# A change to a kernel

A Trainium2 kernel in Tile for eight cores. Each change is traced through the code before it is run; then its result is given, and at the end why.

## The inputs

From the reference program:

~~~python
D_MODEL = 1024
BATCH = 1
SEQ = 1024
DEPTH = 1
FOX_HEADS = 8
FOX_DIM = 64
FOX_W = FOX_HEADS * FOX_DIM
DSA_HEADS = 8
DSA_DIM = 64
DSA_W = DSA_HEADS * DSA_DIM
IDX_HEADS = 8
IDX_DIM = 64
TOPK_MAX = 256
D_FF = 2816
QB = 128
ALPHA = (2.0 * DEPTH) ** 0.25
BETA = (8.0 * DEPTH) ** -0.25
LN_EPS = 1e-5
NEG_INF = -1e30
IDX_SCALE = (IDX_HEADS ** -0.5) * (IDX_DIM ** -0.5)
IN_WIDTHS = (FOX_W, FOX_W, FOX_W, FOX_HEADS,
             DSA_W, DSA_W, DSA_W, IDX_HEADS * IDX_DIM, IDX_DIM, IDX_HEADS,
             D_MODEL, D_MODEL)
IN_SCALES = (1.0, 1.0, BETA, 1.0,
             1.0, 1.0, BETA, 1.0, 1.0, 1.0,
             1.0, 1.0)
N_IN = sum(IN_WIDTHS)
kernel_name = "fox_dsa_gated_hybrid_deepnorm"
_drawn_inputs = setup_float32
def setup_float32(seed: int = 0) -> dict:
    key = jax.random.key(0)
    keys = jax.random.split(key, 32)
    f32 = jnp.float32
    def nrm(k, shape, fan_in, scale=1.0):
        return jax.random.normal(k, shape, f32) * (scale * fan_in ** -0.5)
    x = jax.random.normal(keys[0], (BATCH, SEQ, D_MODEL), f32)
    in_keys = jax.random.split(keys[1], len(IN_WIDTHS))
    w_in = jnp.concatenate(
        [nrm(kk, (DEPTH, D_MODEL, w), D_MODEL, s)
         for kk, w, s in zip(in_keys, IN_WIDTHS, IN_SCALES)], axis=-1)
    b_forget = jax.random.uniform(keys[2], (DEPTH, FOX_HEADS), f32, 1.0, 6.0)
    w_branch_a = nrm(keys[3], (DEPTH, FOX_W, D_MODEL), FOX_W)
    w_branch_b = nrm(keys[4], (DEPTH, DSA_W, D_MODEL), DSA_W)
    w_out = nrm(keys[5], (DEPTH, D_MODEL, D_MODEL), D_MODEL, BETA)
    ln1_g = 1.0 + 0.02 * jax.random.normal(keys[6], (DEPTH, D_MODEL), f32)
    ln1_b = 0.02 * jax.random.normal(keys[7], (DEPTH, D_MODEL), f32)
    w_ffn_in = nrm(keys[8], (DEPTH, D_MODEL, 2 * D_FF), D_MODEL, BETA)
    w_ffn_out = nrm(keys[9], (DEPTH, D_FF, D_MODEL), D_FF, BETA)
    ln2_g = 1.0 + 0.02 * jax.random.normal(keys[10], (DEPTH, D_MODEL), f32)
    ln2_b = 0.02 * jax.random.normal(keys[11], (DEPTH, D_MODEL), f32)
    return {"x": x, "w_in": w_in, "b_forget": b_forget,
            "w_branch_a": w_branch_a, "w_branch_b": w_branch_b, "w_out": w_out,
            "ln1_g": ln1_g, "ln1_b": ln1_b,
            "w_ffn_in": w_ffn_in, "w_ffn_out": w_ffn_out,
            "ln2_g": ln2_g, "ln2_b": ln2_b}
def setup_float32(seed=0):
    import zlib
    import numpy as np
    out = dict(_drawn_inputs(seed))
    spreads = {}
    factors = {'ln1_g': 2.732, 'ln1_b': 2.854, 'ln2_g': 2.926, 'ln2_b': 2.83}
    for name, (base, spread) in spreads.items():
        noise = np.random.default_rng([zlib.crc32(name.encode()), seed]).standard_normal(out[name].shape)
        drawn = base * np.exp(spread * noise) if base else spread * noise
        out[name] = __import__('jax').numpy.asarray(drawn.astype(out[name].dtype))
    for name, factor in factors.items():
        out[name] = (out[name] * factor).astype(out[name].dtype)
    return out
def setup_inputs():
    return {k: jnp.asarray(v).astype(jnp.bfloat16) for k, v in setup_float32(0).items()}
~~~

## The kernel

This version passes the check below.

~~~python
import numpy as np
import ml_dtypes
import concourse.tile as tile
import concourse.bass as bass
from concourse import mybir
BF = mybir.dt.bfloat16
F32 = mybir.dt.float32
ACT = mybir.ActivationFunctionType
ALU = mybir.AluOpType
AX = mybir.AxisListType
NEG = -1e30
BIG = 2.0 ** 64
ALPHA = 2.0 ** 0.25
LN_EPS = 1e-5
NTRI = 9
PV_ORDER = (0, 2, 3, 4, 5, 6, 7, 1)
O_FQ, O_FK, O_FV, O_FL = 0, 512, 1024, 1536
O_DQ, O_DK, O_DV = 1544, 2056, 2568
O_IQ, O_IK, O_IW, O_GA = 3080, 3592, 3656, 3664
def input_shard_spec():
    return {}
def _tables():
    bf = ml_dtypes.bfloat16
    i = np.arange(128)
    ident = np.eye(128, dtype=np.float32)
    tri_q = np.where(i[None, :] > i[:, None], NEG, 0.0)
    tri_k = np.where(i[:, None] > i[None, :], NEG, 0.0)
    ones = np.ones((128, 128))
    cbf = np.concatenate([ident, tri_q, np.full((128, 128), NEG), tri_k, 2048.0 * ident], axis=1).astype(bf)
    pow3 = np.broadcast_to(3.0 ** np.arange(NTRI + 1), (128, NTRI + 1))
    cf = np.concatenate([(i[:, None] <= i[None, :]).astype(np.float32), ones, pow3], axis=1).astype(np.float32)
    k = np.arange(1024)
    p = np.arange(128)
    causal = np.zeros((8, 128, 1024), np.float32)
    alibi = np.zeros((8, 2, 1024), np.float32)
    for c in range(8):
        q = 256 * (3 - p // 32) + 32 * c + p % 32
        causal[c] = np.where(k[None, :] > q[:, None], NEG, 0.0)
        slope = 2.0 ** -(c + 1.0)
        alibi[c, 0] = slope * (8 * (k // 8))
        alibi[c, 1] = slope * (k % 8)
    return cbf, cf, causal.astype(bf), alibi.astype(bf)
def kernel(tc, ins, outs):
    nc = tc.nc
    V, S, T, G = nc.vector, nc.scalar, nc.tensor, nc.gpsimd
    GROUP = [list(range(8))]
    cbf_d, cf_d, causal_d, alibi_d = [
        nc.inline_tensor(a, name=n) for a, n in zip(_tables(), ("cbf", "cf", "causal", "alibi"))
    ]
    x, w_in, out = ins["x"][0], ins["w_in"][0], outs[0][0]
    pid = nc.sync.partition_id()
    with (
        tc.tile_pool(name="big", bufs=1) as big,
        tc.tile_pool(name="misc", bufs=1) as misc,
        tc.tile_pool(name="two", bufs=2) as two,
        tc.tile_pool(name="pb", bufs=2, space=bass.MemoryType.PSUM) as pb,
        tc.tile_pool(name="psm", bufs=4, space=bass.MemoryType.PSUM) as psm,
    ):
        A, B, C = 0, 90112, 135168
        xc = big.tile([128, 1024], BF, name="xc", offset=A)
        xcT = big.tile([128, 8, 128], BF, name="xcT", offset=A + 2048)
        junk = big.tile([128, 512], BF, name="junk", offset=A + 4096)
        wA = big.tile([128, 8, 128], BF, name="wA", offset=A + 16384)
        wB = big.tile([128, 8, 128], BF, name="wB", offset=A + 18432)
        wv = big.tile([128, 8, 129], BF, name="wv", offset=A + 20480)
        w_idx = big.tile([128, 8, 584], BF, name="w_idx", offset=A + 22656)
        wdq = big.tile([128, 8, 512], BF, name="wdq", offset=A + 32000)
        wg = big.tile([128, 8, 2048], BF, name="wg", offset=A + 40192)
        PT = big.tile([128, 8, 1024], BF, name="PT", offset=A + 72960)
        xT = big.tile([128, 8, 8, 128], BF, name="xT", offset=B)
        Kd = big.tile([128, 8, 1024], BF, name="Kd", offset=B + 16384)
        Vd = big.tile([128, 8, 8, 65], BF, name="Vd", offset=B + 32768)
        score = big.tile([128, 1024], F32, name="score", offset=C)
        scr = big.tile([128, 1024], F32, name="scr", offset=C + 4096)
        Ac = big.tile([128, 1024], BF, name="Ac", offset=C + 8192)
        Nb = big.tile([128, 1024], BF, name="Nb", offset=C + 10240)
        cb = big.tile([128, 1024], BF, name="cb", offset=C + 12288)
        diw = big.tile([128, 8, 128], BF, name="diw", offset=C + 14336)
        iqT = big.tile([128, 8, 128], BF, name="iqT", offset=C + 16384)
        ikT = big.tile([128, 8, 128], BF, name="ikT", offset=C + 18432)
        dksrc = big.tile([66, 1024], BF, name="dksrc", offset=C + 20480)
        dvsrc = big.tile([128, 8, 65], BF, name="dvsrc", offset=C + 22528)
        Rs = [big.tile([128, 1024], BF, name=f"R{i}", offset=C + 24576 + 2048 * i) for i in range(2)]
        iks = big.tile([64, 128], BF, name="iks", offset=C + 28672)
        def behind(a, b):
            tc.add_manual_dep(a.ins, b.ins.name, mybir.DependencyInfo(mybir.DependencyClass.NoSync, mybir.DependencyReason.DATA), reason="order")
        def after(a, b):
            tc.add_manual_dep(a.ins, b.ins.name, mybir.DependencyInfo(mybir.DependencyClass.Sync, mybir.DependencyReason.DATA), reason="order")
        cbf = misc.tile([128, 640], BF, name="cbf")
        cf = misc.tile([128, 256 + NTRI + 1], F32, name="cf")
        ident, tri_q, _, tri_k, ident2k = [cbf[:, i * 128:(i + 1) * 128] for i in range(5)]
        neg_tri_k = cbf[:, 256:512]
        triU, ones_f, pow3 = cf[:, 0:128], cf[:, 128:256], cf[:, 256:257 + NTRI]
        xr = misc.tile([128, 1024], BF, name="xr")
        def wsl(lo, n):
            return w_in[:, lo:lo + n].rearrange("(k p) c -> p k c", p=128)
        def whead(lo, n=64):
            return w_in[:, bass.ds(pid * 64 + lo, n)].rearrange("(k p) c -> p k c", p=128)
        S.preload_act_table_set("natural_log_exp_and_others")
        dma = nc.sync.dma_start
        V.memset(junk[:], 0.0)
        def warm(n):
            ps = psm.tile([128, 512], F32, name="jk", tag="s")
            for _ in range(n):
                T.matmul(ps[:], junk[:, 0:128], junk[:], start=True, stop=True)
        warm(9)
        xv = x.rearrange("(j c r) d -> j c r d", j=4, c=8)
        S.dma_start(out=cbf[:], in_=cbf_d[:, :])
        S.dma_start(out=w_idx[:, :, 512:584], in_=w_in[:, O_IK:O_IK + 72].rearrange("(k p) c -> p k c", p=128))
        for g in range(4):
            dma(out=xr[32 * g:32 * g + 32, :], in_=xv[3 - g, bass.ds(pid, 1), :, :].rearrange("o r d -> (o r) d"))
        for c0 in (0, 256):
            dma(out=w_idx[:, :, c0:c0 + 256], in_=w_in[:, O_IQ + c0:O_IQ + c0 + 256].rearrange("(k p) c -> p k c", p=128))
        dma(out=xc[:], in_=x[bass.ds(pid * 128, 128), :])
        G.memset(ikT[64:128], 0.0)
        G.memset(iqT[64:128], 0.0)
        flip = [0]
        def evac(out, in_, scale=None):
            flip[0] ^= 1
            if flip[0]:
                if scale is None:
                    V.tensor_copy(out, in_)
                else:
                    V.tensor_scalar(out, in_, scale, None, ALU.mult)
            else:
                S.activation(out, in_, ACT.Copy, scale=1.0 if scale is None else scale)
        def transpose_rows(dst, src, n, scale=None):
            ps = psm.tile([128, n, 128], BF, name="tp", tag="s")
            for k in range(n):
                T.transpose(ps[:, k, :], src[:, k * 128:(k + 1) * 128], ident)
            evac(dst, ps[:], scale)
        xrT = misc.tile([128, 8, 128], BF, name="xrT")
        for h in range(2):
            transpose_rows(xrT[:, 4 * h:4 * h + 4, :], xr[:, 512 * h:512 * h + 512], 4)
        warm(2)
        ps = psm.tile([72, 128], F32, name="ikp", tag="s")
        for k in range(8):
            T.matmul(ps[:], w_idx[:, k, 512:584], xrT[:, k, :], start=k == 0, stop=k == 7)
        V.tensor_copy(iks[:], ps[0:64, :])
        ps = psm.tile([128, 8], F32, name="iwp", tag="s")
        for k in range(8):
            T.matmul(ps[:], xrT[:, k, :], w_idx[:, k, 576:584], start=k == 0, stop=k == 7)
        iw = misc.tile([128, 8], F32, name="iw")
        V.tensor_copy(iw[:], ps[:])
        for h in range(8):
            dgate = V.tensor_scalar(diw[:, h, :], ident, iw[:, h:h + 1], None, ALU.mult)
        iqv = iqT[0:64].rearrange("p (m two) r -> p m two r", two=2)
        for mh in range(2):
            ps = psm.tile([128, 2, 128], F32, name="iqp", tag="s")
            for m in range(2):
                for k in range(8):
                    c0 = (2 * mh + m) * 128
                    T.matmul(ps[:, m, :], w_idx[:, k, c0:c0 + 128], xrT[:, k, :], start=k == 0, stop=k == 7)
            S.copy(iqv[:, 2 * mh:2 * mh + 2, 1, :], ps[64:128])
            V.tensor_copy(iqv[:, 2 * mh:2 * mh + 2, 0, :], ps[0:64])
        transpose_rows(xcT[:], xc[:], 8)
        with tc.collective(replica_groups=GROUP, shared_outs=[ikT[0:64], xT[:]], sems=2) as cc:
            inc = [cc.remote_dma_broadcast_einops(ikT[0:64], iks[:], remote_sem=cc.sems[0], repeat="R p f -> S p R f")]
            trig = cc.last_trigger
            inc.append(cc.remote_dma_broadcast_einops(xT[:].rearrange("p t k f -> p t (k f)"), xcT[:].rearrange("p k f -> p (k f)"),
                                                  remote_sem=cc.sems[1], repeat="R p f -> S p R f"))
            cc.wait_inc(cc.sems[0], inc[0], acquire=[ikT[0:64]])
            cc.wait_inc(cc.sems[1], inc[1], acquire=[xT[:]])
        def late(ap, v):
            behind(G.memset(ap, v), trig)
        Vf = misc.tile([128, 8, 65], BF, name="Vf")
        late(Vf[:, :, 64:65], 2.0)
        late(dvsrc[:, :, 64:65], 2.0)
        Qf = misc.tile([128, 1024], BF, name="Qf", tag="qf")
        Kf = misc.tile([128, 1024], BF, name="Kf", tag="kf")
        late(Qf[64:128, :], 0.0)
        late(Qf[64:66, :], 1.0)
        late(Kf[64:128, :], 0.0)
        late(Kf[96:97, :], 1.0)
        for t in range(4, 8):
            w = 128 - 32 * (t // 2)
            late(PT[:, t, :].rearrange("p (c q) -> p c q", c=8)[:, :, w:96], 0.0)
        Qd = misc.tile([128, 8, 128], BF, name="Qd")
        late(Qd[64:128, :, :], 0.0)
        late(Qd[64:66, :, :], -1.0 / BIG)
        late(Kd[64:128, :, :], 0.0)
        ikv = ikT[:].rearrange("p c (g r) -> p g c r", g=4)[:, ::-1]
        def idx_scores(h):
            out = []
            for n in range(2):
                ps = psm.tile([128, 512], F32, name="ixp", tag="s")
                out.append((ps, T.matmul(ps[:], iqT[:, h, :], ikv[:, 2 * n:2 * n + 2], start=True, stop=True)))
            return out
        acc = pb.tile([128, 1024], F32, name="acc", tag="b")
        isc = {0: idx_scores(0), 1: idx_scores(1)}
        gate = isc[0][0][1]
        for h in range(8):
            R = Rs[h % 2]
            S.activation(R[:, 0:512], isc[h][0][0][:], ACT.Relu)
            lastR = V.tensor_scalar(R[:, 512:1024], isc[h][1][0][:], 0.0, None, ALU.max)
            for n in range(2):
                lastidx = T.matmul(acc[:, n * 512:(n + 1) * 512], diw[:, h, :], R[:, n * 512:(n + 1) * 512], start=h == 0, stop=h == 7)
            if h + 2 < 8:
                isc[h + 2] = idx_scores(h + 2)
        for o, i in ((wA[:, :, 64:128], whead(O_DK)), (wA[:, :, 0:64], whead(O_FK)), (wv[:, :, 0:64], whead(O_FV)), (wv[:, :, 64:128], whead(O_DV)),
                     (wv[:, :, 128:129], w_in[:, bass.ds(pid + O_FL, 1)].rearrange("(k p) c -> p k c", p=128))):
            after(dma(out=o, in_=i), dgate)
        after(dma(out=cb[:], in_=causal_d[bass.ds(pid, 1), :, :].rearrange("o r d -> (o r) d")), gate)
        after(dma(out=cf[:], in_=cf_d[:, :]), gate)
        after(dma(out=dksrc[64:66, :], in_=alibi_d[bass.ds(pid, 1), :, :].rearrange("o r d -> (o r) d")), gate)
        after(dma(out=wB[:], in_=whead(O_FQ, 128)), gate)
        bfor = misc.tile([128, 1], BF, name="bfor")
        after(dma(out=bfor[:], in_=ins["b_forget"][0:1, bass.ds(pid, 1)].to_broadcast([128, 1])), gate)
        after(dma(out=wdq[:], in_=wsl(O_DQ, 512)), gate)
        for i in range(4):
            wgl = dma(out=wg[:, :, i * 512:(i + 1) * 512], in_=wsl(O_GA + i * 512, 512))
            after(wgl, gate)
        hi0 = misc.tile([128, 1], F32, name="hi0")
        nlo = misc.tile([128, 1], F32, name="nlo")
        V.tensor_tensor_reduce(score[:], acc[:], cb[:], 1.0, -3e38, ALU.add, ALU.max, hi0[:])
        V.tensor_tensor_reduce(scr[:], cb[:], acc[:], 1.0, -3e38, ALU.subtract, ALU.max, nlo[:])
        rng = misc.tile([128, 1], F32, name="rng")
        SC = misc.tile([128, NTRI + 1], F32, name="SC")
        NS = misc.tile([128, NTRI + 1], F32, name="NS")
        cnt = misc.tile([128, NTRI + 1], F32, name="cnt")
        sgn = misc.tile([128, NTRI], F32, name="sgn")
        tb = misc.tile([128, NTRI + 1, 2], F32, name="tb")
        cst = misc.tile([128, NTRI, 2], F32, name="cst")
        hh = misc.tile([128, NTRI, 2], F32, name="hh")
        V.tensor_scalar(nlo[:], nlo[:], 0.0, None, ALU.max)
        V.scalar_tensor_tensor(rng[:], hi0[:], 0.0, nlo[:], ALU.max, ALU.add)
        V.tensor_scalar(rng[:], rng[:], 1.0001, 1e-30, ALU.mult, ALU.add)
        V.reciprocal(rng[:], rng[:])
        V.tensor_scalar(SC[:], pow3, rng[:], None, ALU.mult)
        V.scalar_tensor_tensor(rng[:], nlo[:], -1.0, rng[:], ALU.mult, ALU.mult)
        V.tensor_scalar(tb[:, 0, 0:1], rng[:], 1.0 / 3, None, ALU.add)
        V.tensor_scalar(tb[:, 0, 1:2], rng[:], 2.0 / 3, None, ALU.add)
        V.tensor_scalar(NS[:], SC[:], -1.0, None, ALU.mult)
        cmpv = scr[:].bitcast(BF)[:, 0:1024]
        for n in range(NTRI):
            last = n == NTRI - 1
            S.activation(Ac[:], score[:], ACT.Sign, bias=tb[:, n, 1:2], scale=NS[:, n:n + 1], accum_out=sgn[:, n:n + 1])
            V.scalar_tensor_tensor(cmpv, score[:], SC[:, n:n + 1], tb[:, n, 0:1].to_broadcast([128, 1024]),
                                   ALU.mult, ALU.is_ge, cnt[:, n:n + 1])
            for i, o in enumerate((-1.05, 0.05) if last else (-2.0 / 3, -1.0 / 3)):
                G.tensor_scalar(cst[:, n, i:i + 1], tb[:, n, 0:1], 3.0, o, ALU.mult, ALU.add)
            V.scalar_tensor_tensor(hh[:, n, :], sgn[:, n:n + 1].to_broadcast([128, 2]), 512.5, cst[:, n, :], ALU.is_le, ALU.add)
            V.scalar_tensor_tensor(tb[:, n + 1, :], cnt[:, n:n + 1].to_broadcast([128, 2]), 255.5, hh[:, n, :], ALU.is_ge, ALU.add)
        MB = misc.tile([128, 1024], BF, name="MB")
        V.tensor_scalar(Ac[:], score[:], SC[:, NTRI:NTRI + 1], tb[:, NTRI, 0:1], ALU.mult, ALU.is_lt)
        V.scalar_tensor_tensor(Nb[:], score[:], SC[:, NTRI:NTRI + 1], tb[:, NTRI, 1:2].to_broadcast([128, 1024]),
                               ALU.mult, ALU.is_le, cnt[:, NTRI:NTRI + 1])
        def proj_pair(w):
            ps = pb.tile([128, 1024], F32, name="ps", tag="b")
            for n in range(2):
                for k in range(8):
                    behind(T.matmul(ps[:, n * 512:(n + 1) * 512], w[:, k, :], xT[:, 4 * n:4 * n + 4, k, :], start=k == 0, stop=k == 7), lastidx)
            return ps
        fl = misc.tile([128, 8], F32, name="fl")
        for t0, nt in ((0, 3), (3, 3), (6, 2)):
            ps = psm.tile([128, nt, 129], F32, name="vp", tag="s")
            for t in range(nt):
                for k in range(8):
                    behind(T.matmul(ps[:, t, :], xT[:, t0 + t, k, :], wv[:, k, :], start=k == 0, stop=k == 7), lastidx)
            with tc.high_priority():
                V.tensor_copy(fl[:, t0:t0 + nt].unsqueeze(2), ps[:, :, 128:129])
                S.copy(dvsrc[:, t0:t0 + nt, 0:64], ps[:, :, 64:128])
                V.tensor_copy(Vf[:, t0:t0 + nt, 0:64], ps[:, :, 0:64])
        psk = proj_pair(wA)
        S.copy(dksrc[0:64, :], psk[64:128, :])
        with tc.collective(replica_groups=GROUP, shared_outs=[Kd[0:66], Vd[:]], sems=1) as cc:
            (recv,) = cc.sems
            inc = cc.remote_dma_broadcast_einops(Kd[0:66], dksrc[:], remote_sem=recv, repeat="R p f -> S p R f")
            inc += cc.remote_dma_broadcast_einops(
                Vd[:].rearrange("p h t d -> p h (t d)"), dvsrc[:].rearrange("p t d -> p (t d)"),
                remote_sem=recv, repeat="R p f -> S p R f")
            cc.wait_inc(recv, inc, acquire=[Kd[0:66], Vd[:]])
        ps = proj_pair(wB)
        S.activation(Qf[0:64, :], ps[0:64, :], ACT.Copy, scale=0.125)
        with tc.high_priority():
            e = misc.tile([128, 8], F32, name="e")
            r = misc.tile([128, 8], F32, name="r")
            L = misc.tile([128, 8], F32, name="L")
            Lp = misc.tile([128, 2, 8], F32, name="Lp")
            bff = misc.tile([128, 2], F32, name="bff")
            G.tensor_copy(bff[:, 0:1], bfor[:])
            G.tensor_scalar(bff[:, 1:2], bfor[:], -1.0, None, ALU.mult)
            S.activation(e[:], fl[:], ACT.Abs, bias=bff[:, 0:1])
            S.activation(r[:], fl[:], ACT.Relu, bias=bff[:, 1:2], scale=-1.0)
            S.activation(e[:], e[:], ACT.Exp, scale=-1.0)
            lnop = S.activation(e[:], e[:], ACT.Ln, bias=1.0)
            G.tensor_tensor(L[:], r[:], e[:], ALU.add)
            G.memset(Lp[:, 0, 0:1], 0.0)
            G.tensor_copy(Lp[:, 0, 1:8], L[:, 0:7])
            for i, d in enumerate((1, 2, 4)):
                a, b = Lp[:, i % 2], Lp[:, (i + 1) % 2]
                G.tensor_copy(b[:, 0:d], a[:, 0:d])
                G.tensor_tensor(b[:, d:8], a[:, d:8], a[:, 0:8 - d], ALU.add)
            ps = psm.tile([128, 8], F32, name="cps", tag="s")
            T.matmul(ps[:], triU, L[:], start=True, stop=False)
            T.matmul(ps[:], ones_f, Lp[:, 1], start=False, stop=True)
            negc = misc.tile([128, 8], F32, name="negc")
            S.copy(negc[:], ps[:])
            chl = misc.tile([128, 8, 2], BF, name="chl")
            G.tensor_copy(chl[:, :, 0], negc[:])
            G.tensor_tensor(negc[:], negc[:], chl[:, :, 0], ALU.subtract)
            G.tensor_copy(chl[:, :, 1], negc[:])
            G.tensor_tensor(negc[:], negc[:], chl[:, :, 1], ALU.subtract)
            for t in range(8):
                T.matmul(psk[64:66, t * 128:(t + 1) * 128], chl[:, t, :], ident, start=True, stop=True, tile_position=(0, 64))
            S.copy(Kf[0:66, :], psk[0:66, :])
        ps = psm.tile([128, 4, 128], F32, name="dqp", tag="s")
        for m in range(4):
            for k in range(8):
                T.matmul(ps[:, m, :], wdq[:, k, m * 128:(m + 1) * 128], xrT[:, k, :], start=k == 0, stop=k == 7)
        qdv = Qd[0:64].rearrange("p (m two) r -> p m two r", two=2)
        S.activation(qdv[:, :, 0, :], ps[0:64], ACT.Copy, scale=-0.125 / BIG)
        S.activation(qdv[:, :, 1, :], ps[64:128], ACT.Copy, scale=-0.125 / BIG)
        tg = [misc.tile([128, 8, 128], BF, name=f"tg{i}") for i in range(2)]
        nm = misc.tile([128, 8], BF, name="nm")
        def gate_part(q):
            br, mh = q // 2, q % 2
            ps = psm.tile([128, 4, 128], F32, name="gp", tag="s")
            for m in range(4):
                c0 = br * 1024 + mh * 512 + m * 128
                for k in range(8):
                    T.matmul(ps[:, m, :], wg[:, k, c0:c0 + 128], xrT[:, k, :], start=k == 0, stop=k == 7)
            after(S.activation(tg[br][:, 4 * mh:4 * mh + 4, :], ps[:], ACT.Tanh, scale=0.5), lnop)
        def fox_max(i):
            n = (i + 1) * 128
            ps = pb.tile([128, 1024], F32, name="ps", tag="b") if n > 512 else psm.tile([128, 512], F32, name="ps5", tag="s")
            for lo in range(0, n, 512):
                hi = min(n, lo + 512)
                T.matmul(ps[:, lo:hi], Qf[:, i * 128:n], Kf[:, lo:hi], start=True, stop=hi < n)
            T.matmul(ps[:, n - 128:n], ident, tri_q, start=False, stop=True)
            V.reduce_max(nm[:, i:i + 1], ps[:, 0:n], axis=AX.X, negate=True)
        for i in range(8):
            fox_max(i)
            if 2 <= i < 6:
                gate_part(i - 2)
        ps = pb.tile([128, 1024], F32, name="ps", tag="b")
        for i in range(8):
            T.matmul(ps[96:97, i * 128:(i + 1) * 128], nm[:, i:i + 1], ident, start=True, stop=True, tile_position=(0, 96))
        S.copy(Qf[96:97, :], ps[96:97, :])
        V.tensor_tensor_scan(scr[:], Ac[:], Nb[:], cnt[:, NTRI:NTRI + 1], ALU.add, ALU.subtract)
        lev = pb.tile([128, 1024], F32, name="lev", tag="b")
        for n in range(2):
            sl = slice(n * 512, (n + 1) * 512)
            T.matmul(lev[:, sl], ident2k, Ac[:, sl], start=True, stop=False)
            T.matmul(lev[:, sl], ident2k, Nb[:, sl], start=False, stop=True)
        tk = V.scalar_tensor_tensor(MB[:], scr[:], 1280.5, lev[:], ALU.add, ALU.is_le)
        def dsa_scores(h):
            ps = pb.tile([128, 1024], F32, name="ps", tag="b")
            for n in range(2):
                T.matmul(ps[:, n * 512:(n + 1) * 512], Qd[:, h, :], Kd[:, h, n * 512:(n + 1) * 512], start=True, stop=True)
            return ps
        def fox_probs(t):
            q0 = 256 * (t // 2)
            if t < 4:
                ps, b0 = pb.tile([128, 1024], F32, name="ps", tag="b"), 0
            else:
                ps, b0 = psm.tile([128, 512], F32, name="ps5", tag="s"), 512
            for lo, hi in ((q0, 512), (max(512, q0), 1024)):
                if lo >= hi:
                    continue
                diag = lo <= t * 128 < hi
                T.matmul(ps[:, lo - b0:hi - b0], Kf[:, t * 128:(t + 1) * 128], Qf[:, lo:hi], start=True, stop=not diag)
                if diag and t % 2:
                    T.matmul(ps[:, q0 - b0:q0 - b0 + 256], ident, neg_tri_k, start=False, stop=True)
                elif diag:
                    T.matmul(ps[:, q0 - b0:q0 - b0 + 128], ident, tri_k, start=False, stop=True)
            nj = 4 - t // 2
            S.activation(PT[:, t].rearrange("p (c g r) -> p g c r", c=8, g=4)[:, 0:nj][:, ::-1],
                         ps[:, q0 - b0:1024 - b0].rearrange("p (j c r) -> p j c r", j=nj, c=8), ACT.Exp, bias=negc[:, t:t + 1])
        sps = {}
        for t in range(8):
            fox_probs(t)
            if t == 3:
                sps[0] = dsa_scores(0)
        oasrc = misc.tile([128, 8, 64], BF, name="oasrc")
        oarcv = misc.tile([128, 8, 64], BF, name="oarcv")
        ra = misc.tile([128, 8], F32, name="ra")
        def normalize(dst, ps, r, b):
            pv = ps[:].rearrange("p (c d) -> p c d", d=65)
            V.reciprocal(r[:, 4 * b:4 * b + 4], pv[:, :, 64])
            V.tensor_tensor(dst[:, 4 * b:4 * b + 4, :], pv[:, :, 0:64],
                            r[:, 4 * b:4 * b + 4].unsqueeze(2).to_broadcast([128, 4, 64]), ALU.mult)
        def fox_out():
            for b in range(2):
                ps = psm.tile([128, 260], F32, name="fpv", tag="s")
                for c in range(4 * b, 4 * b + 4):
                    o0 = (c % 4) * 65
                    for t in PV_ORDER:
                        w = 128 if t < 2 else 96
                        T.matmul(ps[0:w, o0:o0 + 65], PT[:, t, c * 128:c * 128 + w], Vf[:, t, :], start=t == 0, stop=t == 1)
                normalize(oasrc, ps, ra, b)
            with tc.collective(replica_groups=GROUP, shared_outs=[oarcv[:]], sems=1) as cc:
                (recv,) = cc.sems
                inc = cc.remote_dma_broadcast_einops(oarcv[:], oasrc[:], remote_sem=recv, rearrange="R P S F -> S P R F")
                cc.wait_inc(recv, inc, acquire=[oarcv[:]])
        wa = big.tile([128, 4, 1024], BF, name="wa", offset=C)
        wb = big.tile([128, 4, 1024], BF, name="wb", offset=C + 8192)
        wo = big.tile([128, 8, 1024], BF, name="wo", offset=C + 16384)
        lnr = [misc.tile([128, 1024], BF, name=f"lnr{i}", tag=t) for i, t in enumerate(("qf", "kf", "l2", "l3"))]
        win = [big.tile([128, 8, 2, 512 if i < 5 else 256], BF, name=f"win{i}", offset=A + 16384 * i) for i in range(6)]
        prev = [wgl, wgl]
        def chain(out, in_):
            d = dma(out=out, in_=in_)
            after(d, prev[-2])
            prev.append(d)
        def load_win(i):
            w = 512 if i < 5 else 256
            for half in range(2):
                c0 = half * 2816 + i * 512
                chain(win[i][:, :, half, :], ins["w_ffn_in"][0][:, c0:c0 + w].rearrange("(k p) c -> p k c", p=128))
        load_win(0)
        chain(wo[:, 0:4, :], ins["w_out"][0, 0:512].rearrange("(k p) c -> p k c", p=128))
        chain(wo[:, 4:8, :], ins["w_out"][0, 512:1024].rearrange("(k p) c -> p k c", p=128))
        load_win(1)
        chain(wa[:], ins["w_branch_a"][0].rearrange("(k p) c -> p k c", p=128))
        chain(wb[:], ins["w_branch_b"][0].rearrange("(k p) c -> p k c", p=128))
        load_win(2)
        load_win(3)
        for i, n in enumerate(("ln1_g", "ln1_b", "ln2_g", "ln2_b")):
            chain(lnr[i][:], ins[n][0:1, :].to_broadcast([128, 1024]))
        load_win(4)
        load_win(5)
        oaT = misc.tile([128, 4, 128], BF, name="oaT")
        obT = misc.tile([128, 4, 128], BF, name="obT")
        mg = [big.tile([128, 4, 128], F32, name=f"mg{i}", offset=B + 12288 + 2048 * i) for i in range(2)]
        mt = [big.tile([128, 4, 128], F32, name=f"mt{i}", offset=B + 8192 + 2048 * i) for i in range(2)]
        def branch(oT, w, n):
            ps = psm.tile([128, 4, 128], F32, name="bp", tag="s")
            for m in range(4):
                for k in range(4):
                    c0 = n * 512 + m * 128
                    T.matmul(ps[:, m, :], w[:, k, c0:c0 + 128], oT[:, k, :], start=k == 0, stop=k == 3)
            return ps
        mx = misc.tile([128, 8], F32, name="mx")
        Ps = [misc.tile([128, 1024], BF, name=f"P{i}") for i in range(2)]
        Phs = [big.tile([128, 832], BF, name=f"Ph{i}", offset=B + 4096 + 1664 * i) for i in range(2)]
        pso = [None, None]
        ob = misc.tile([128, 8, 64], BF, name="ob")
        rb = misc.tile([128, 8], F32, name="rb")
        scds = [big.tile([128, 1024], F32, name="scd0", offset=B + 8192), big.tile([128, 1024], F32, name="scd1", offset=B)]
        def dsa_pv(h):
            Ph, o0 = Phs[h % 2], (h % 4) * 65
            if h % 4 == 0:
                pso[h // 4] = psm.tile([128, 260], F32, name="pso", tag="s")
            po = pso[h // 4]
            for t in PV_ORDER:
                w = 128 if t < 2 else 96
                o = 128 * t if t < 2 else 96 * t + 64
                T.matmul(po[0:w, o0:o0 + 65], Ph[:, o:o + w], Vd[:, h, t, :], start=t == 0, stop=t == 1)
        def dsa_norm(b):
            normalize(ob, pso[b], rb, b)
        def dsa_tr(b):
            transpose_rows(obT[:, 2 * b:2 * b + 2, :], ob[:, 4 * b:4 * b + 4, :].rearrange("p h d -> p (h d)"), 2)
        sps[1] = dsa_scores(1)
        for h in range(8):
            scd, P, Ph = scds[h % 2], Ps[h % 2], Phs[h % 2]
            V.tensor_tensor_reduce(scd[:], sps[h][:], MB[:], BIG, 3e38, ALU.add, ALU.min, mx[:, h:h + 1])
            lastexp = S.activation(P[:], scd[:], ACT.Exp, bias=mx[:, h:h + 1], scale=-1.0)
            if h + 2 < 8:
                sps[h + 2] = dsa_scores(h + 2)
            for half in range(2):
                ps = psm.tile([128, 512], BF, name="ptp", tag="s")
                for t in range(4 * half, 4 * half + 4):
                    w = 128 if t < 2 else 96
                    o = (128 * t if t < 2 else 96 * t + 64) - 448 * half
                    T.transpose(ps[:, o:o + w], P[0:w, t * 128:(t + 1) * 128], ident[0:w, 0:w])
                if half == 0:
                    V.tensor_copy(Ph[:, 0:448], ps[:, 0:448])
                else:
                    S.copy(Ph[:, 448:832], ps[:, 0:384])
            if h == 0:
                fox_out()
            if h:
                dsa_pv(h - 1)
            if h == 5:
                dsa_norm(0)
                transpose_rows(oaT[:], oarcv[:].rearrange("p h d -> p (h d)"), 4)
            if h >= 6:
                n = h - 6
                ps = branch(oaT, wa, n)
                V.scalar_tensor_tensor(mg[n][:], tg[0][:, 4 * n:4 * n + 4, :], 1.0, ps[:], ALU.add, ALU.mult)
        dsa_pv(7)
        after(S.preload_act_table_set("silu_and_others"), lastexp)
        dsa_tr(0)
        dsa_norm(1)
        dsa_tr(1)
        mT = misc.tile([128, 8, 128], BF, name="mT", tag="mo")
        for n in range(2):
            ps = branch(obT, wb, n)
            V.scalar_tensor_tensor(mt[n][:], tg[1][:, 4 * n:4 * n + 4, :], 1.0, ps[:], ALU.add, ALU.mult)
            V.tensor_add(mT[:, 4 * n:4 * n + 4, :], mg[n][:], mt[n][:])
        def layer_stats(zt, tagn):
            st = misc.tile([128, 2, 6], F32, name=f"st{tagn}")
            mv = misc.tile([128, 2], F32, name=f"mv{tagn}")
            rs = misc.tile([128, 1], F32, name=f"rs{tagn}")
            for n in range(2):
                V.bn_stats(st[:, n, :], zt[:, n * 512:(n + 1) * 512])
            V.bn_aggr(mv[:], st[:].rearrange("p a b -> p (a b)"))
            V.tensor_scalar(rs[:], mv[:, 1:2], LN_EPS, None, ALU.add)
            G.tensor_tensor(rs[:], rs[:], mhalf[:], ALU.pow)
            return mv, rs
        mhalf = misc.tile([128, 1], F32, name="mhalf")
        G.memset(mhalf[:], -0.5)
        g1c = misc.tile([128, 8], F32, name="g1c")
        b1c = misc.tile([128, 8], F32, name="b1c")
        lnb = misc.tile([128, 2, 8], BF, name="lnb")
        with nc.allow_non_contiguous_dma("layer norm vectors"):
            after(G.dma_start(out=lnb[:, 0, :], in_=ins["ln1_g"][0].rearrange("(k p) -> p k", p=128)), gate)
            after(G.dma_start(out=lnb[:, 1, :], in_=ins["ln1_b"][0].rearrange("(k p) -> p k", p=128)), gate)
        behind(V.tensor_copy(g1c[:], lnb[:, 0, :]), tk)
        behind(V.tensor_copy(b1c[:], lnb[:, 1, :]), tk)
        z1 = big.tile([128, 1024], F32, name="z1", offset=C + 12288)
        pso2 = [psm.tile([128, 512], F32, name="wop", tag="s") for _ in range(2)]
        for kh in range(2):
            for n in range(2):
                sl = slice(n * 512, (n + 1) * 512)
                for k in range(4 * kh, 4 * kh + 4):
                    T.matmul(pso2[n][:], mT[:, k, :], wo[:, k, sl], start=k == 0, stop=k == 7)
        for n in range(2):
            sl = slice(n * 512, (n + 1) * 512)
            V.scalar_tensor_tensor(z1[:, sl], xr[:, sl], ALPHA, pso2[n][:], ALU.mult, ALU.add)
        mv, rs = layer_stats(z1, "1")
        y1 = misc.tile([128, 1024], BF, name="y1", tag="my")
        V.tensor_scalar(y1[:], z1[:], mv[:, 0:1], rs[:], ALU.subtract, ALU.mult)
        x1T = big.tile([128, 8, 128], BF, name="x1T", offset=C)
        x1a = big.tile([128, 1024], F32, name="x1a", offset=C + 2048)
        hT = big.tile([128, 22, 128], BF, name="hT", offset=C + 6144)
        every = [big.tile([128, 8, 512], BF, name=f"every{i}", offset=C + 12288 + 8192 * i) for i in range(2)]
        for half in range(2):
            ps = psm.tile([128, 4, 128], BF, name="tp", tag="s")
            for k in range(4 * half, 4 * half + 4):
                T.transpose(ps[:, k - 4 * half, :], y1[:, k * 128:(k + 1) * 128], ident)
            for k in range(4 * half, 4 * half + 4):
                if half:
                    S.activation(x1T[:, k, :], ps[:, k - 4, :], ACT.Identity, bias=b1c[:, k:k + 1], scale=g1c[:, k:k + 1])
                else:
                    x1e = V.tensor_scalar(x1T[:, k, :], ps[:, k, :], g1c[:, k:k + 1], b1c[:, k:k + 1], ALU.mult, ALU.add)
        wf2 = big.tile([128, 22, 1024], BF, name="wf2", offset=B)
        for k0, k1 in ((8, 12), (12, 17), (17, 22), (0, 4), (4, 8)):
            chain(wf2[:, k0:k1, :], ins["w_ffn_out"][0, 128 * k0:128 * k1, :].rearrange("(k p) c -> p k c", p=128))
        psy = [psm.tile([128, 512], F32, name="psy", tag="s") for _ in range(2)]
        for i in range(6):
            w = 512 if i < 5 else 256
            m = w // 128
            ps = pb.tile([128, 2, 4, 128], F32, name="ps", tag="b")
            for half in range(2):
                for j in range(m):
                    for k in range(8):
                        T.matmul(ps[:, half, j, :], win[i][:, k, half, j * 128:(j + 1) * 128], x1T[:, k, :], start=k == 0, stop=k == 7)
            sg = two.tile([128, 4, 128], BF, name="sg")
            S.activation(sg[:, 0:m], ps[:, 0, 0:m], ACT.Silu)
            V.tensor_tensor(hT[:, 4 * i:4 * i + m, :], sg[:, 0:m], ps[:, 1, 0:m], ALU.mult)
        for n in range(2):
            sl = slice(n * 512, (n + 1) * 512)
            for k in (*range(8, 22), *range(8)):
                T.matmul(psy[n][:], hT[:, k, :], wf2[:, k, sl], start=k == 8, stop=k == 7)
        behind(V.tensor_tensor(x1a[:], y1[:], lnr[0][:], ALU.mult), x1e)
        V.tensor_tensor(x1a[:], x1a[:], lnr[1][:], ALU.add)
        z2 = x1a
        for n in range(2):
            sl = slice(n * 512, (n + 1) * 512)
            V.scalar_tensor_tensor(z2[:, sl], x1a[:, sl], ALPHA, psy[n][:], ALU.mult, ALU.add)
        mv, rs = layer_stats(z2, "2")
        yo = misc.tile([128, 1024], BF, name="yo", tag="mo")
        ov = out.rearrange("(j c r) d -> j r c d", j=4, c=8)
        for n in range(2):
            sl = slice(n * 512, (n + 1) * 512)
            V.scalar_tensor_tensor(z2[:, sl], z2[:, sl], mv[:, 0:1], lnr[2][:, sl], ALU.subtract, ALU.mult)
            V.scalar_tensor_tensor(yo[:, sl], z2[:, sl], rs[:], lnr[3][:, sl], ALU.mult, ALU.add)
        with tc.collective(replica_groups=GROUP, shared_outs=[e[:] for e in every], sems=2) as cc:
            incs = [cc.remote_dma_broadcast_einops(every[n][:], yo[:, n * 512:(n + 1) * 512], remote_sem=cc.sems[n], repeat="R p f -> S p R f") for n in range(2)]
            for n in range(2):
                cc.wait_inc(cc.sems[n], incs[n], acquire=[every[n][:]])
        for n in range(2):
            for g in range(4):
                (nc.sync if g % 2 else nc.scalar).dma_start(out=ov[3 - g, :, :, n * 512:(n + 1) * 512], in_=every[n][32 * g:32 * g + 32])
~~~

## The check

Each version is built for the chip and then run in the instruction-level simulator with its race detector on. The run must end, and the outputs must be finite and agree with the reference within bounds. A version can fail by a data race, a semaphore race, a deadlock, NaN or inf, wrong values, a read of memory that it has not written, or a refusal by the build. The simulator fills memory that was never written with NaN and refuses most reads of bytes that still belong to an earlier tile. Tile gives a tile its slot at its first write; tiles of one tag take their slots in the order in which the code first writes them, while other ready work may be reordered; a deadlock over slots is found when the kernel is built. The race detector takes semaphore waits and drains, with what follows from them, as order. Queue order serves between TensorE's matmuls and transposes, except in the row-tile case below; on another engine it does not order a compute instruction's write after an earlier compute instruction's read, whatever the distance. It also counts as data races, when nothing orders them, two engines on one PSUM bank and 32-partition quadrant, reads included; two matmuls from different row tiles of one tiling mode into one bank and quadrant; and two Pool instructions in which different Q7 cores both read or both write the same 16 partitions, the cores being counted from each operand's start partition. A wait on an engine's compute instruction covers its earlier compute instructions. Most reads of SBUF or PSUM bytes last written under another tensor's name are refused, padding included.

## Change 1, to the kernel above

~~~diff
--- before.py
+++ after.py
@@ -136,7 +136,7 @@
         ps = psm.tile([72, 128], F32, name="ikp", tag="s")
         for k in range(8):
             T.matmul(ps[:], w_idx[:, k, 512:584], xrT[:, k, :], start=k == 0, stop=k == 7)
-        V.tensor_copy(iks[:], ps[0:64, :])
+        cbgate = V.tensor_copy(iks[:], ps[0:64, :])
         ps = psm.tile([128, 8], F32, name="iwp", tag="s")
         for k in range(8):
             T.matmul(ps[:], xrT[:, k, :], w_idx[:, k, 576:584], start=k == 0, stop=k == 7)
@@ -164,8 +164,8 @@
         def late(ap, v):
             behind(G.memset(ap, v), trig)
         Vf = misc.tile([128, 8, 65], BF, name="Vf")
-        late(Vf[:, :, 64:65], 2.0)
-        late(dvsrc[:, :, 64:65], 2.0)
+        late(Vf[:, :, 64:65], 1.0)
+        late(dvsrc[:, :, 64:65], 1.0)
         Qf = misc.tile([128, 1024], BF, name="Qf", tag="qf")
         Kf = misc.tile([128, 1024], BF, name="Kf", tag="kf")
         late(Qf[64:128, :], 0.0)
@@ -197,11 +197,12 @@
                 lastidx = T.matmul(acc[:, n * 512:(n + 1) * 512], diw[:, h, :], R[:, n * 512:(n + 1) * 512], start=h == 0, stop=h == 7)
             if h + 2 < 8:
                 isc[h + 2] = idx_scores(h + 2)
-        for o, i in ((wA[:, :, 64:128], whead(O_DK)), (wA[:, :, 0:64], whead(O_FK)), (wv[:, :, 0:64], whead(O_FV)), (wv[:, :, 64:128], whead(O_DV)),
-                     (wv[:, :, 128:129], w_in[:, bass.ds(pid + O_FL, 1)].rearrange("(k p) c -> p k c", p=128))):
+        after(dma(out=cb[:], in_=causal_d[bass.ds(pid, 1), :, :].rearrange("o r d -> (o r) d")), cbgate)
+        for o, i in ((wv[:, :, 0:64], whead(O_FV)), (wv[:, :, 64:128], whead(O_DV)),
+                     (wv[:, :, 128:129], w_in[:, bass.ds(pid + O_FL, 1)].rearrange("(k p) c -> p k c", p=128)), (cf[:], cf_d[:, :])):
             after(dma(out=o, in_=i), dgate)
-        after(dma(out=cb[:], in_=causal_d[bass.ds(pid, 1), :, :].rearrange("o r d -> (o r) d")), gate)
-        after(dma(out=cf[:], in_=cf_d[:, :]), gate)
+        after(dma(out=wA[:, :, 64:128], in_=whead(O_DK)), gate)
+        after(dma(out=wA[:, :, 0:64], in_=whead(O_FK)), gate)
         after(dma(out=dksrc[64:66, :], in_=alibi_d[bass.ds(pid, 1), :, :].rearrange("o r d -> (o r) d")), gate)
         after(dma(out=wB[:], in_=whead(O_FQ, 128)), gate)
         bfor = misc.tile([128, 1], BF, name="bfor")
@@ -262,7 +263,8 @@
                 S.copy(dvsrc[:, t0:t0 + nt, 0:64], ps[:, :, 64:128])
                 V.tensor_copy(Vf[:, t0:t0 + nt, 0:64], ps[:, :, 0:64])
         psk = proj_pair(wA)
-        S.copy(dksrc[0:64, :], psk[64:128, :])
+        for n in range(2):
+            S.copy(dksrc[0:64, n * 512:n * 512 + 512], psk[64:128, n * 512:n * 512 + 512])
         with tc.collective(replica_groups=GROUP, shared_outs=[Kd[0:66], Vd[:]], sems=1) as cc:
             (recv,) = cc.sems
             inc = cc.remote_dma_broadcast_einops(Kd[0:66], dksrc[:], remote_sem=recv, repeat="R p f -> S p R f")
@@ -303,7 +305,8 @@
             G.tensor_tensor(negc[:], negc[:], chl[:, :, 1], ALU.subtract)
             for t in range(8):
                 T.matmul(psk[64:66, t * 128:(t + 1) * 128], chl[:, t, :], ident, start=True, stop=True, tile_position=(0, 64))
-            S.copy(Kf[0:66, :], psk[0:66, :])
+            for n in range(2):
+                S.copy(Kf[0:66, n * 512:n * 512 + 512], psk[0:66, n * 512:n * 512 + 512])
         ps = psm.tile([128, 4, 128], F32, name="dqp", tag="s")
         for m in range(4):
             for k in range(8):
@@ -313,6 +316,10 @@
         S.activation(qdv[:, :, 1, :], ps[64:128], ACT.Copy, scale=-0.125 / BIG)
         tg = [misc.tile([128, 8, 128], BF, name=f"tg{i}") for i in range(2)]
         nm = misc.tile([128, 8], BF, name="nm")
+        nm2 = misc.tile([128, 8, 2], F32, name="nm2")
+        mone = misc.tile([128, 1], F32, name="mone")
+        late(mone[:], -1.0)
+        late(nm2[:], 3e38)
         def gate_part(q):
             br, mh = q // 2, q % 2
             ps = psm.tile([128, 4, 128], F32, name="gp", tag="s")
@@ -320,7 +327,11 @@
                 c0 = br * 1024 + mh * 512 + m * 128
                 for k in range(8):
                     T.matmul(ps[:, m, :], wg[:, k, c0:c0 + 128], xrT[:, k, :], start=k == 0, stop=k == 7)
-            after(S.activation(tg[br][:, 4 * mh:4 * mh + 4, :], ps[:], ACT.Tanh, scale=0.5), lnop)
+            e = big.tile([128, 4, 128], F32, name=f"sge{q}", offset=C + 12288 + 2048 * (q % 2))
+            S.activation(e[:], ps[:], ACT.Exp, scale=-1.0)
+            G.tensor_scalar(e[:], e[:], 1.0, None, ALU.add)
+            G.tensor_tensor(tg[br][:, 4 * mh:4 * mh + 4, :].rearrange("p m r -> p (m r)"), e[:].rearrange("p m r -> p (m r)"),
+                            mone[:].to_broadcast([128, 512]), ALU.pow)
         def fox_max(i):
             n = (i + 1) * 128
             ps = pb.tile([128, 1024], F32, name="ps", tag="b") if n > 512 else psm.tile([128, 512], F32, name="ps5", tag="s")
@@ -328,15 +339,16 @@
                 hi = min(n, lo + 512)
                 T.matmul(ps[:, lo:hi], Qf[:, i * 128:n], Kf[:, lo:hi], start=True, stop=hi < n)
             T.matmul(ps[:, n - 128:n], ident, tri_q, start=False, stop=True)
-            V.reduce_max(nm[:, i:i + 1], ps[:, 0:n], axis=AX.X, negate=True)
+            for lo in range(0, n, 512):
+                V.reduce_max(nm2[:, i, lo // 512:lo // 512 + 1], ps[:, lo:min(n, lo + 512)], axis=AX.X, negate=True)
         for i in range(8):
             fox_max(i)
-            if 2 <= i < 6:
-                gate_part(i - 2)
+        V.tensor_tensor(nm[:], nm2[:, :, 0], nm2[:, :, 1], ALU.min)
         ps = pb.tile([128, 1024], F32, name="ps", tag="b")
         for i in range(8):
             T.matmul(ps[96:97, i * 128:(i + 1) * 128], nm[:, i:i + 1], ident, start=True, stop=True, tile_position=(0, 96))
-        S.copy(Qf[96:97, :], ps[96:97, :])
+        for n in range(2):
+            S.copy(Qf[96:97, n * 512:n * 512 + 512], ps[96:97, n * 512:n * 512 + 512])
         V.tensor_tensor_scan(scr[:], Ac[:], Nb[:], cnt[:, NTRI:NTRI + 1], ALU.add, ALU.subtract)
         lev = pb.tile([128, 1024], F32, name="lev", tag="b")
         for n in range(2):
@@ -370,8 +382,8 @@
         sps = {}
         for t in range(8):
             fox_probs(t)
-            if t == 3:
-                sps[0] = dsa_scores(0)
+        sps[0] = dsa_scores(0)
+        sps[1] = dsa_scores(1)
         oasrc = misc.tile([128, 8, 64], BF, name="oasrc")
         oarcv = misc.tile([128, 8, 64], BF, name="oarcv")
         ra = misc.tile([128, 8], F32, name="ra")
@@ -393,6 +405,9 @@
                 (recv,) = cc.sems
                 inc = cc.remote_dma_broadcast_einops(oarcv[:], oasrc[:], remote_sem=recv, rearrange="R P S F -> S P R F")
                 cc.wait_inc(recv, inc, acquire=[oarcv[:]])
+        fox_out()
+        for q in range(4):
+            gate_part(q)
         wa = big.tile([128, 4, 1024], BF, name="wa", offset=C)
         wb = big.tile([128, 4, 1024], BF, name="wb", offset=C + 8192)
         wo = big.tile([128, 8, 1024], BF, name="wo", offset=C + 16384)
@@ -451,7 +466,6 @@
             normalize(ob, pso[b], rb, b)
         def dsa_tr(b):
             transpose_rows(obT[:, 2 * b:2 * b + 2, :], ob[:, 4 * b:4 * b + 4, :].rearrange("p h d -> p (h d)"), 2)
-        sps[1] = dsa_scores(1)
         for h in range(8):
             scd, P, Ph = scds[h % 2], Ps[h % 2], Phs[h % 2]
             V.tensor_tensor_reduce(scd[:], sps[h][:], MB[:], BIG, 3e38, ALU.add, ALU.min, mx[:, h:h + 1])
@@ -468,8 +482,6 @@
                     V.tensor_copy(Ph[:, 0:448], ps[:, 0:448])
                 else:
                     S.copy(Ph[:, 448:832], ps[:, 0:384])
-            if h == 0:
-                fox_out()
             if h:
                 dsa_pv(h - 1)
             if h == 5:
@@ -478,7 +490,7 @@
             if h >= 6:
                 n = h - 6
                 ps = branch(oaT, wa, n)
-                V.scalar_tensor_tensor(mg[n][:], tg[0][:, 4 * n:4 * n + 4, :], 1.0, ps[:], ALU.add, ALU.mult)
+                V.tensor_tensor(mg[n][:], tg[0][:, 4 * n:4 * n + 4, :], ps[:], ALU.mult)
         dsa_pv(7)
         after(S.preload_act_table_set("silu_and_others"), lastexp)
         dsa_tr(0)
@@ -487,7 +499,7 @@
         mT = misc.tile([128, 8, 128], BF, name="mT", tag="mo")
         for n in range(2):
             ps = branch(obT, wb, n)
-            V.scalar_tensor_tensor(mt[n][:], tg[1][:, 4 * n:4 * n + 4, :], 1.0, ps[:], ALU.add, ALU.mult)
+            V.tensor_tensor(mt[n][:], tg[1][:, 4 * n:4 * n + 4, :], ps[:], ALU.mult)
             V.tensor_add(mT[:, 4 * n:4 * n + 4, :], mg[n][:], mt[n][:])
         def layer_stats(zt, tagn):
             st = misc.tile([128, 2, 6], F32, name=f"st{tagn}")
~~~

### Trace

1. Hunks in order.
 - `cbgate` names the copy into `iks`.
 - The ones columns of `Vf` and `dvsrc` go from 2.0 to 1.0.
 - The load order and gates of `cb`, `wv`, `cf` and `wA` change.
 - The copies psk→`dksrc` and psk→`Kf` become two 512-column halves each.
 - New `nm2` [128,8,2] F32 and `mone` [128,1] F32 in `misc`, filled by `late`.
 - `gate_part` computes Exp, +1, pow −1 through `sge{q}` at C+12288 or C+14336.
 - `fox_max` reduces per 512 columns, then a `min` makes `nm`. The gates leave that loop.
 - The `Qf[96:97]` copy is split.
 - `sps[0]`, `sps[1]`, `fox_out()` and the four gates now follow all `fox_probs`.
 - The two `ALU.add, ALU.mult` gate products become plain products.

2. Arithmetic of the gates. Before: the ones column of 2.0 makes the denominator 2·sum, so the attention is halved, and (1+tanh(x/2)) = 2σ(x). The product is σ·attention. After: the denominator is sum, and the factor is (1+exp(−x))^−1 = σ(x). The `mg` and `mt` products use `tg` directly. Both branches change together: `Vf` feeds `oasrc`, and `dvsrc` feeds `Vd` and `ob`. Values agree.

3. Load order. The sync queue now meets `cb` first, waiting for `cbgate`; that copy needs `w_idx[:, :, 512:584]` (scalar queue) and `xr` (sync, issued earlier). Then `wv` and `cf` wait for `dgate`, which needs `iw`. Then `wA` waits for `gate`, the first index matmul, which needs `ikT` from the first collective. Does any of these feed its own gate? `iks`, `iw` and `ikT` use neither `cb`, `wv`, `cf` nor `wA`. All three `wv` slices, both `wA` halves, `cb` and `cf` are still loaded once. No cycle.

4. Split psk copies. psk is [128,1024] F32, two banks of 512 columns. The copy of n=0 reads bank 0 of rows 64–127, and may run while TensorE writes columns 512–1023 in bank 1. The Trainium skill's PSUM page says that different banks run clean together. Later `T.matmul(psk[64:66, ...])` for t=0..3 writes bank 0 and t=4..7 bank 1; the halves of `S.copy(Kf[0:66, ...])` read exactly those, 0–511 and 512–1023. Tile tracks the write after the `dksrc` reads. The union of halves equals the old operand. Closed.

5. `fox_max`. i=0: n=128, one reduce into `nm2[:,0,0:1]`. i=3: n=512, one reduce. i=4: n=640, reduces of [0:512] into slot 0 and [512:640] into slot 1. i=7: 512 and 512. The mask matmul lies in the last chunk (i=4: columns 512–639), so the first reduce can start while bank 1 is written; the banks differ. Each chunk of i≥4 holds unmasked keys, so the maxima are finite.
 Who writes slot 1 for i=0..3? `late(nm2[:], 3e38)` fills all 16 values first in code, and the V writes follow as tracked WAW. `negate=True` yields −max; min(−a,−b) = −max(a,b), and min(−a, 3e38) = −a. `nm` is still bf16. Both inputs start at partition 0, so the quadrants agree. Closed.

6. `Qf[96:97]`. Matmuls i=0..3 write columns 0–511 (bank 0) and i=4..7 bank 1; each half copy reads one bank. All `fox_max` reads of `Qf` precede in code, with a tracked WAR. Closed.

7. `gate_part` operands. ps is one bank, [128,4,128] F32. Exp reads PSUM and writes SBUF. `G.tensor_scalar(e, e, 1.0, None, add)` is SBUF only. The pow has `e` as [128,512], `mone` broadcast with step 0, and a bf16 output in a contiguous slice of `tg`. GpSimd touches no PSUM. Pow on G is the operation already used in `layer_stats`; its base is 1+exp(−x) ≥ 1, so it is finite. All Pool operands start at partition 0, so each Q7 core keeps to its own partitions. `mone` is written by a memset before its first read. `e` is local to the function and does not disturb the outer `e`.

8. Memory of `sge`. Size 4·128·4 = 2048 bytes. q=0,2: C+12288..14336, exactly `cb`; q=1,3: C+14336..16384, exactly `diw`. `cb` is last read by the two `tensor_tensor_reduce`; `diw` by the index matmuls ending at `lastidx`. Both are earlier in code. sge2 needs sge0's pow read, sge3 sge1's. `wb` at C+8192..16384 lies over all four and comes later in code. Every byte of `sge` is written by Exp before the read.

9. Could `wb` take its place before `sge` and lock up? Tile records accesses in code order, where the gates come first. In that order `wb` waits for the four pows, and these need only `wg`, `xrT` and `mone`, loaded or written ahead. `load_win(2)` lies over `wg` and comes after the gates in code, so no gate waits on it. How the builder places overlapping offsets is not printed in full, so a small doubt stays.

10. PSUM slots. Tag "b": acc, psk, wB, `fox_max` 4–7, the `nm` row, lev, `fox_probs` 0–3, sps0, sps1. That is the old sequence; sps0 and sps1 fill both slots until the h=0 and h=1 reduces, and nothing else asks before sps2. Tag "s", four slots: ps5 ×4, ps5 ×4 (t=4..7), fpv ×2, gp ×4, then ptp. fpv is freed by `normalize`, gp by Exp. None waits for a later tile. `pso` usage is unchanged.

11. Moved calls. `fox_out()` needs `PT`, `Vf`, `oasrc`, `oarcv`, `ra` and `normalize`, all defined above it. The collective order stays 1, 2, fox, final on every core. `oarcv` is still read at h=5. `dsa_scores` is defined before its two new calls, and `MB` is needed only by the reduce.

12. Activation tables. Dropping `after(..., lnop)` is safe because Exp is in `natural_log_exp_and_others`, which holds exp and ln. Could a gate Exp run after the Silu preload? The preload waits for the h=7 exp. That needs sps[7], hence the h=5 reduce and the h=3 exp on `scd1`. The h=5 exp also needs the h=3 transposes off `Ps[1]`, and their ptp tiles come after all gp tiles, whose slots have likely turned over by then.

13. Space. big ends at 135168+32768 = 167936. Summing misc with 32-byte padding gives about 38720, `two` 2048: 208704. `nm2` 64 and `mone` 32 make 208800, below the limit of about 208 KiB (per the Trainium skill's SBUF page).

14. Weighing: no fault was found. The riskiest new access is the `sge` overlay under `wb`, closed by code order and the late `chain(wb[:], ...)`. The forecast is that the version passes, with residual doubt on how the builder orders that overlay.

Verdict before the run: it passes the check (chance of passing: 85 in 100).

### Result

The version passed the check.

## Why change 1 passed

A near version deadlocked:

~~~text
concourse.bass_interp.DeadlockException: Deadlock detected!
Tile sge0_899 (needed by I-900, InstActivation from kernel.py::331) is waiting for a slot of tag 'offset=147456 bytes=2048 bufs=1 align_bytes=32' of pool 'big' (bufs=1); live tiles on the bytes of that tag's free slots: wb_745.
Tile sge1_936 (needed by I-937, InstActivation from kernel.py::331) is waiting for a slot of tag 'offset=149504 bytes=2048 bufs=1 align_bytes=32' of pool 'big' (bufs=1); live tiles on the bytes of that tag's free slots: wb_745.
[cut]
~~~

From that version to this one:

~~~diff
--- before.py
+++ after.py
@@ -406,4 +406,7 @@
                 inc = cc.remote_dma_broadcast_einops(oarcv[:], oasrc[:], remote_sem=recv, rearrange="R P S F -> S P R F")
                 cc.wait_inc(recv, inc, acquire=[oarcv[:]])
+        fox_out()
+        for q in range(4):
+            gate_part(q)
         wa = big.tile([128, 4, 1024], BF, name="wa", offset=C)
         wb = big.tile([128, 4, 1024], BF, name="wb", offset=C + 8192)
@@ -464,7 +467,4 @@
         def dsa_tr(b):
             transpose_rows(obT[:, 2 * b:2 * b + 2, :], ob[:, 4 * b:4 * b + 4, :].rearrange("p h d -> p (h d)"), 2)
-        fox_out()
-        for q in range(4):
-            gate_part(q)
         for h in range(8):
             scd, P, Ph = scds[h % 2], Ps[h % 2], Phs[h % 2]
~~~

The place where this could most easily have broken is the gate scratch. `e = big.tile([128, 4, 128], F32, name=f"sge{q}", offset=C + 12288 + 2048 * (q % 2))` gives bytes 147456 and 149504, both inside `wb` at `offset=C + 8192` (143360 to 151552). In the passing version `fox_out()` and `for q in range(4): gate_part(q)` stand before the `chain(wb[:], ...)` load, so all four `sge` tiles are first written, in code order, before `wb`. `wb` then waits for the pows that read them. As loaded or computed data those pows need only `wg`, `xrT` and `mone`; their scratch takes the bytes of `cb` and `diw`, and none of these waits for `wb`.

The near version has the same two statements after `dsa_tr`, below the load. Its message says that `sge0_899` and `sge1_936` wait for slots whose live tile is `wb_745`. `wb` stays live until its last readers, the matmuls of `branch(obT, wb, n)`. These need `obT`, which comes out of the head loop, and the `ptp` tiles of that loop take slots of tag "s" after the four `gp` tiles. The Exps that would free the `gp` tiles have no `sge` bytes to write to, so all four slots stay full and the loop cannot reach `obT`. This closing of the cycle is read from the code; the message is cut. The deciding rule, from the check's text and the message, is that a tile takes its bytes at its first write and holds them while live.

On a chip. No chip run of this version is shown, and a pass in the simulator leaves that open.

The trace in hindsight. The forecast was right. Step 9 decided it, with step 8's overlay: the gates stand before the `wb` load in code, and `wb` shares their bytes. The result settles the doubt left open there, "how the builder places overlapping offsets is not printed in full"; that doubt was a guess about the builder, and the near version's message shows what the other order does. Recounted: `sge0` starts at 135168 + 12288 = 147456 and `sge1` at 149504, the offsets in the message; `wb` ends at 151552. `nm2` is 64 bytes per partition, and `big` ends at 167936 with `Kd` and `Vd` below C.

To carry over. When new scratch is laid at a fixed offset over a buffer that is loaded later, check that every first write of the scratch stands in the code before that buffer's load, and that nothing the scratch's readers need waits for that buffer.
